# A change to a kernel

A Trainium2 kernel in raw Bass. Each change is traced through the code before it is run; then its result is given, and at the end why.

## The inputs

From the reference program:

~~~python
D_MODEL = 1024
BATCH = 1
SEQ = 1024
DEPTH = 1
N_META = 16
CHUNK = 64
GDN_HEADS = 8
GDN_DK = 128
GDN_DV = 128
GDN_CONV = 4
RET_HEADS = 4
RET_DK = 256
RET_DV = 256
D_FF = 2816
FFN_CONV = 3
ROPE_BASE = 10000.0
EPS = 1e-6
GDN_QK = GDN_HEADS * GDN_DK
GDN_V = GDN_HEADS * GDN_DV
RET_QK = RET_HEADS * RET_DK
RET_V = RET_HEADS * RET_DV
IN_WIDTHS = (GDN_QK, GDN_QK, GDN_V, GDN_V, GDN_HEADS, GDN_HEADS,
             RET_QK, RET_QK, RET_V, RET_V, D_MODEL, D_MODEL)
D_IN = sum(IN_WIDTHS)
SPLIT_IDX = tuple(int(i) for i in np.cumsum(IN_WIDTHS)[:-1])
kernel_name = 'hybrid_gdn_retention_convffn_meta'
_drawn_inputs = setup_inputs
def setup_inputs(seed: int = 0) -> dict:
    key = jax.random.key(seed)
    ks = jax.random.split(key, 16)
    f32 = jnp.float32
    nrm = lambda k, shape, s: jax.random.normal(k, shape, f32) * s
    dt = jnp.exp(jax.random.uniform(ks[6], (DEPTH, GDN_HEADS), f32, math.log(1e-3), math.log(1e-1)))
    return {
        'x': nrm(ks[0], (BATCH, SEQ, D_MODEL), 1.0),
        'meta': nrm(ks[1], (N_META, D_MODEL), 1.0),
        'norm1': 1.0 + nrm(ks[2], (DEPTH, D_MODEL), 0.02),
        'w_in': nrm(ks[3], (DEPTH, D_MODEL, D_IN), D_MODEL ** -0.5),
        'gdn_conv_w': nrm(ks[4], (DEPTH, GDN_CONV, 2 * GDN_QK + GDN_V), GDN_CONV ** -0.5),
        'gdn_a_log': jnp.log(jax.random.uniform(ks[5], (DEPTH, GDN_HEADS), f32, 1.0, 16.0)),
        'gdn_dt_bias': dt + jnp.log(-jnp.expm1(-dt)),
        'gdn_norm': 1.0 + nrm(ks[7], (DEPTH, GDN_DV), 0.02),
        'w_out': nrm(ks[8], (DEPTH, D_MODEL, D_MODEL), D_MODEL ** -0.5),
        'norm2': 1.0 + nrm(ks[9], (DEPTH, D_MODEL), 0.02),
        'w_ffn_up': nrm(ks[10], (DEPTH, D_MODEL, 2 * D_FF), D_MODEL ** -0.5),
        'ffn_conv_w': nrm(ks[11], (DEPTH, FFN_CONV, 2 * D_FF), FFN_CONV ** -0.5),
        'ffn_conv_b': nrm(ks[12], (DEPTH, 2 * D_FF), 0.02),
        'w_ffn_down': nrm(ks[13], (DEPTH, D_FF, D_MODEL), D_FF ** -0.5),
        'norm_f': 1.0 + nrm(ks[14], (D_MODEL,), 0.02),
    }
def setup_inputs(seed=0):
    import zlib
    import numpy as np
    out = dict(_drawn_inputs(seed))
    spreads = {}
    factors = {'norm1': 3.116, 'gdn_norm': 8.0, 'norm2': 10.973, 'ffn_conv_b': 22.117, 'norm_f': 23.601}
    for name, (base, spread) in spreads.items():
        noise = np.random.default_rng([zlib.crc32(name.encode()), seed]).standard_normal(out[name].shape)
        drawn = base * np.exp(spread * noise) if base else spread * noise
        out[name] = __import__('jax').numpy.asarray(drawn.astype(out[name].dtype))
    for name, factor in factors.items():
        out[name] = (out[name] * factor).astype(out[name].dtype)
    return out
~~~

## The kernel

This version passes the check below. Parts that the changes do not touch are left out, as marked.

~~~python
import math
from contextlib import ExitStack
import numpy as np
import concourse.bass as bass
from concourse import mybir
F32 = mybir.dt.float32
F32R = mybir.dt.float32r
ACT = mybir.ActivationFunctionType
ALU = mybir.AluOpType
AX = mybir.AxisListType
SB_BASE, SB_BYTES = 16512, 212832
P = 128
D = 1024
KC = D // P
# ... lines 15 to 19 left out
T = FRONT + META + SEQ
# ... lines 21 to 23 left out
N3 = T // 3
GH = 8
RH = 4
# ... lines 27 to 29 left out
GCONV = 4
FCONV = 3
EPS = 1e-6
SLOTS = 2
# ... lines 34 to 47 left out
PAR_GCONV = 0
PAR_N1 = PAR_GCONV + GCONV * 24
# ... lines 50 to 55 left out
PAR_A = PAR_FCONV
# ... lines 57 to 63 left out
C_BELOW = C_UPTO + P
C_L5 = C_BELOW + P
C_RDEC = C_L5 + 64
C_RROW = C_RDEC + RH * CH
C_RCOL = C_RROW + RH * CH
C_BLK = C_RCOL + RH
# ... lines 70 to 72 left out
BATCH = 4
NBATCH = 3
B32 = 32
INV_STEPS = 2 + 2 * (B32 - 1)
Q_EPS = EPS * P * P
def shape_constants():
    c = np.zeros((P, C_W_ALL), np.float64)
    i = np.arange(P)
    c[:, C_ID:C_ID + P] = np.eye(P)
# ... lines 82 to 84 left out
    c[:, C_BLK:C_BLK + 4] = i[:, None] // B32 == np.arange(4)[None, :]
    upto = i[:, None] <= i[None, :]
# ... lines 87 to 94 stand in the diff
        dec = np.where(upto, np.exp(np.minimum(i[None, :] - i[:, None], CH) * lg[h]), 0) * scale
        c[:, C_RDEC + CH * h:C_RDEC + CH * h + CH] = dec
        c[:, C_RROW + CH * h:C_RROW + CH * h + CH] = np.exp((i[None, :] + 1) * lg[h])
        c[:, C_RCOL + h] = np.exp((CH - 1 - i) * lg[h]) * scale
    half = HALF
    inv = (1.0 / (np.float32(10000.0) ** (np.arange(half, dtype=np.float32) / np.float32(half)))).astype(np.float32)
    pos = np.arange(META + SEQ, dtype=np.float32)
    ang = (pos[None, :] * inv[:, None]).astype(np.float32).astype(np.float64)
    rope = np.zeros((P, 2, T))
    rope[:, :, FRONT:] = np.stack([np.cos(ang), np.sin(ang)], 1)
    return c.astype(np.float32), rope.astype(np.float32)
def project_block(pe, psum, bank, wh, wl, xh, xl, k, col, n):
    for part, (w, x) in enumerate(((wh, xh), (wh, xl), (wl, xh))):
        for j in range(3):
            mm = pe.matmul(psum[:, bank + j, 0:n], w[:, k, :], x[:, k, col + n * j:col + n * j + n],
                           start=(k == 0 and part == 0), stop=(k == KC - 1 and part == 2))
    return mm
def project(pe, psum, bank, wh, wl, xh, xl, col, n, block_ready=None):
# ... lines 113 to 115 left out
        mm = project_block(pe, psum, bank, wh, wl, xh, xl, k, col, n)
    return mm
def project_two(pe, psum, wh, wl, xh, xl, col, n, block_ready, done, bank=0, by=1):
    for k in range(KC):
        pe.wait_ge(block_ready, k + 1)
        for s in range(SLOTS):
            mm = project_block(pe, psum, bank + 3 * s, wh[s], wl[s], xh, xl, k, col, n)
            if k == KC - 1:
                mm.then_inc(done, by)
def front_plan():
    plan = []
    add = plan.append
# ... lines 128 to 285 left out
def program(nc, io, sc, out):
    with ExitStack() as ctx:
# ... lines 288 to 294 left out
        def sem(name):
            return ctx.enter_context(nc.semaphore("f1_" + name))
        psum = ctx.enter_context(nc.psum_tensor("a_psum", [P, 8, 512], F32))
        arena = ctx.enter_context(nc.sbuf_tensor("arena", [P, SB_BYTES // 4], F32))
        xh = sb("xh", [P, KC, T], F32R)
        xl = sb("xl", [P, KC, T], F32R)
        w_raw = sb("w_raw", [P, KC, P])
        wh = [sb(f"w_hi{s}", [P, KC, P], F32R) for s in range(SLOTS)]
        wl = [sb(f"w_lo{s}", [P, KC, P], F32R) for s in range(SLOTS)]
        post = [sb(f"post{s}", [P, T]) for s in range(5)]
        par = sb("a_par", [P, PAR_A])
# ... lines 306 to 309 left out
        ones_r = sb("ones_r", [P, P], F32R)
# ... lines 311 to 314 left out
        ext = sb("ext", [P, 10 * 1024 + 512])
        post += [sb(f"post{s}", [P, T]) for s in (5, 6)]
        o_hi, o_lo = sb("o_hi", [P, GH, P], F32R), sb("o_lo", [P, GH, P], F32R)
# ... lines 318 to 327 left out
        raw, acc, st = post[0:2], post[2], post[3:5]
# ... lines 329 to 334 left out
        def erow(at, n=1024):
            return tile8(ext[:, at:at + n])
# ... lines 337 to 342 left out
        zero, rms = ext[:, 0:1024], ext[:, 6144:6144 + T]
        grows = ext[0:NCH * GH, 3200:3328]
        rope = ext[:, 1024:1024 + 2 * T].rearrange("p (a t) -> p a t", a=2)
        abT = y[0:2 * GH, 0:2, :].rearrange("p k t -> p (k t)")[:, 0:TW]
        rkd, rv, rqd, r_osq, r_ro, r_ost = (yrow(n) for n in range(6))
        xtmp, diag = y[:, 6, 0:256], yrow(7)
        r_in = erow(0, 3072)
        rS = ext[:, 3072:5120].rearrange("p (h a e) -> p h a e", h=RH, a=2)
        rsc = erow(5120, 512)
        mg, mk, md = (erow(0), erow(1024)), (erow(2048), erow(3072)), (brow(5), brow(6))
        comp, mb, xb, xc, xt = (ext[:, 5632 + 1024 * n:6656 + 1024 * n] for n in range(5))
# ... lines 354 to 370 stand in the diff
        stored = [sem(f"stored{s}") for s in range(2)]
        d_rope, d_conv, a_silu = (sem(n) for n in ("d_rope", "d_conv", "a_silu"))
        pe_ab, ab_step, rows_out, grow_stored = (sem(n) for n in (
            "pe_ab", "ab_step", "rows_out", "grow_stored"))
# ... lines 375 to 382 stand in the diff
            "mk_ld", "mg_ld", "m_st", "xc_ld", "q_ld", "k_ld"))
        v_ld, g_ld, m_ld, p_exp, p_q2, d_z = (sem(n) for n in ("v_ld", "g_ld", "m_ld", "p_exp", "p_q2", "d_z"))
        d_dec, a_dec, a_eg, p_qd, pe_qk, d_attn, pe_q5, d_q5, pe_r5, d_x5, pe_t6, a_x6, pe_q6, a_q6, pe_r6, d_x6 = (
            sem(n) for n in ("d_dec", "a_dec", "a_eg", "p_qd", "pe_qk", "d_attn", "pe_q5", "d_q5", "pe_r5", "d_x5",
                             "pe_t6", "a_x6", "pe_q6", "a_q6", "pe_r6", "d_x6"))
        pe_tv, d_vb, pe_tk, d_kd, pe_kS, d_R, pe_T, a_v, pe_o, a_osq, a_osh, d_osl, pe_su, d_S, pe_oss, a_oln = (
            sem(n) for n in ("pe_tv", "d_vb", "pe_tk", "d_kd", "pe_kS", "d_R", "pe_T", "a_v", "pe_o", "a_osq", "a_osh",
                             "d_osl", "pe_su", "d_S", "pe_oss", "a_oln"))
        a_oro, d_on, oa_st = (sem(n) for n in ("a_oro", "d_on", "oa_st"))
        a_sig, d_gate, o_ld, yb_ld, yb_st = (sem(n) for n in ("a_sig", "d_gate", "o_ld", "yb_ld", "yb_st"))
        h_in, y_high, y_split, h_added, squared, summed, ss_ready, rms2, x2_hi, x2_split = (sem(n) for n in (
            "h_in", "y_high", "y_split", "h_added", "squared", "summed", "ss_ready", "rms2", "x2_hi", "x2_split"))
        f_evac, conv, silu, prod, act_hi, act_lo, d_in, d_hi, d_lo, down, added = (sem(n) for n in (
            "f_evac", "conv", "silu", "prod", "act_hi", "act_lo", "d_in", "d_hi", "d_lo", "down", "added"))
        o_sqd, o_sum, o_ss, o_rms, out_d, out_st = (sem(n) for n in (
# ... lines 398 to 400 left out
        def const(at, n):
            return cst[:, at:at + n]
        ident, ones = const(C_ID, P), const(C_ONES, P)
        eps, epsq = const(C_EPS, 1), const(C_EPSQ, 1)
        def third(buf, j):
            return buf[:, N3 * j:N3 * j + N3]
        def heads(g):
            return slice(4 * g, 4 * g + 4)
        def four(bank):
            return psum[:, bank, :].rearrange("p (h c) -> p h c", c=P)
# ... lines 411 to 418 stand in the diff
            return tab.rearrange("p (o c) -> p o c", o=1)
        def col(tab):
# ... lines 421 to 423 left out
        sq, ssq, rbc = (post[0][:, 0:C_W], post[1][:, 0:C_W]), post[3][:, 0:C_W], post[4][:, 0:C_W]
        f_raw, f_acc = [x[:, 0:C_W] for x in post[0:2]], [x[:, 0:SEQ] for x in post[2:4]]
        o_sqb, o_sum2, o_sq7 = ([x[:, 512 * n:512 * n + 512] for n in range(2)] for x in post[0:3])
# ... lines 427 to 441 left out
        def _(sp):
# ... lines 443 to 450 left out
            for step in plan:
# ... lines 452 to 523 left out
                elif kind == "dl_g":
# ... lines 525 to 529 left out
                    sp.dma_start(dg.rearrange("p h c -> p (h c)"), sc["grow"][c * GH:c * GH + GH, :].rearrange(
                        "(o h) c -> o (h c)", o=1).broadcast_to((P, 1024))).then_inc(g_ld, 16)
                elif kind == "dl_a":
# ... lines 533 to 535 left out
                    elif c == 1:
                        sp.wait_ge(d_rosl, NCH)
# ... lines 538 to 542 left out
                elif kind == "dl_x":
                    c = a[0]
                    if c == 0:
# ... lines 546 to 554 stand in the diff
                        sp.wait_ge(pe_q6, c - 1)
# ... lines 556 to 562 stand in the diff
                        sp.wait_ge(pe_tv, c)
                    else:
                        stored_up_to(T_ZB - 1)
                        sp.wait_ge(d_ron, NCH)
# ... lines 567 to 616 left out
        def _(pe):
# ... lines 618 to 621 left out
            for step in plan:
                kind, a = step[0], step[1:]
                if kind == "proj":
# ... lines 625 to 630 left out
                    else:
                        pe.wait_ge(evac, 3 * T_AB - 3 if t == T_K and j < 2 else u - 1)
# ... lines 633 to 637 left out
                    mm.then_inc(units_done, 1)
                elif kind == "proj3":
                    t = a[0]
                    pe.wait_ge(w_lo, t + 1)
                    for k in range(KC):
                        if t == T_AB:
                            pe.wait_ge(x_split, KC + k + 1)
                        mm = project_block(pe, psum, 2 + 3 * (t - T_AB + 1), wh[t % 2], wl[t % 2], xh, xl, k, 0, N3)
                        if t < T_AB and k < KC - 1:
# ... lines 647 to 659 stand in the diff
                        for c in range(NCH):
                            mm = pe.transpose(psum[:, 7, c * 2 * GH:(c + 1) * 2 * GH],
                                              abT[:, c * CH:c * CH + CH], ident[0:2 * GH, 0:2 * GH])
                        mm.then_inc(pe_ab, 1)
                    elif a[0] == 1:
                        pe.wait_ge(ab_step, 12)
                        pe.matmul(psum[:, 7, 144:216], const(C_TRIU, P), gates[:, :, LOG_G], start=True, stop=True)
# ... lines 667 to 695 left out
                elif kind == "r_out":
# ... lines 697 to 699 left out
                    pe.wait_ge(d_ron, c)
                    if c:
                        pe.wait_ge(p_rqd, c + 1)
                        pe.wait_ge(d_rS, 4 * c)
# ... lines 704 to 712 left out
                    mm.then_inc(pe_ro, 1)
                elif kind == "r_ss":
# ... lines 715 to 723 stand in the diff
                    pe.wait_ge(d_rkd, c + 1)
                    if half:
                        pe.wait_ge(d_rS, 4 * c + 2)
                    for h in range(2 * half, 2 * half + 2):
# ... lines 728 to 730 left out
                        mm.then_inc(pe_rst, 1)
# ... lines 732 to 741 left out
                elif kind == "qk":
# ... lines 743 to 748 left out
                    elif c == 1:
                        pe.wait_ge(d_attn, 2)
                    else:
                        pe.wait_ge(d_ron, NCH)
                    for g in range(2):
                        for h in range(4 * g, 4 * g + 4):
                            mm = pe.matmul(four(4 + g)[:, h % 4, seen(c)], dk[c % 2][:, h, :], dq[c % 2][:, h, seen(c)],
                                           start=True, stop=True)
# ... lines 757 to 780 stand in the diff
                    for h in range(GH):
                        mm = pe.transpose(psum[0:64, 4, h * 64:h * 64 + 64], dxt[c % 2][0:64, h, 0:64],
                                          ident[0:64, 0:64])
                    mm.then_inc(pe_t6, 1)
                elif kind == "l6q":
# ... lines 786 to 792 stand in the diff
                    c = a[0]
# ... lines 794 to 801 stand in the diff
                    pe.wait_ge(v_ld, 16 * (c + 1))
                    if c:
# ... lines 804 to 807 left out
                elif kind == "tk":
# ... lines 809 to 811 left out
                    else:
                        pe.wait_ge(a_roln, NCH)
# ... lines 814 to 948 left out
        def _(act):
# ... lines 950 to 955 left out
            def split_high(t):
                act.wait_ge(*w_seen(t))
                if t >= 2:
                    act.wait_ge(units_done, 3 * (t - 2) + 3)
                act.activation(wh[t % 2][:, :, :], wr(t), ACT.Copy).then_inc(w_hi, 1)
            def y_highs(n):
# ... lines 962 to 964 left out
                act.activation(y_hi[:, n - 8, :], acc[:, 0:C_W], ACT.Copy).then_inc(y_high, 1)
            for step in plan:
                kind, a = step[0], step[1:]
                if kind == "intro":
                    table(LNEXP)
                    split_high(0)
                    act.wait_ge(params_in, 16)
                    for k in range(KC):
                        act.wait_ge(x_in[(k + 2) // 2 if k > 1 else k], 32 if k > 1 else 16)
                        act.activation(xh[:, k, :], y[:, k, :], ACT.Copy, scale=par[:, PAR_N1 + k:PAR_N1 + k + 1]
                                       ).then_inc(x_hi, 1)
# ... lines 976 to 997 stand in the diff
                elif kind == "proj":
                    t, j = a
                    u = 3 * t + j
                    act.wait_ge(units_done, u + 1)
                    src = psum[:, u % 2, 0:N3]
                    if t < T_AB:
                        if j == 0:
                            act.wait_ge(d_rope, 6 * (t // 2) - (3 if t % 2 == 0 else 1))
                        dst = third(raw[t % 2], j)
# ... lines 1007 to 1074 left out
                elif kind == "r_trv":
# ... lines 1076 to 1078 left out
                    act.wait_ge(pe_rst, 4 * c)
                    act.activation(rv.rearrange("p h c -> p (h c)"), two_banks(2), ACT.Copy).then_inc(a_rv, 1)
                elif kind == "r_out":
                    c = a[0]
# ... lines 1083 to 1090 stand in the diff
                    act.wait_ge(pe_rss, c + 1)
                    act.wait_ge(d_ron, c)
                    act.activation(r_ro[:, 0:4, :], four(6), ACT.Ln, bias=eps, scale=1.0 / 256).then_inc(a_roln, 1)
                    act.wait_ge(a_roln, c + 1)
                    act.activation(r_ro[:, 0:4, :], r_ro[:, 0:4, :], ACT.Exp, scale=-0.5).then_inc(a_roro, 1)
# ... lines 1096 to 1100 left out
                elif kind == "comp":
                    c = a[0]
                    act.wait_ge(d_m, 2 * c + 2)
                    act.wait_ge(d_tin, c // BATCH)
                    into = comp.rearrange("p (s a h) -> p s a h", s=B32, a=BATCH)
                    for b in range(4):
                        rows_ = slice(B32 * b, B32 * b + B32)
                        act.activation(into[rows_, :, c % BATCH, :], md[c % 2][rows_, :, rows_].rearrange("p h s -> p s h"),
                                       ACT.Copy).then_inc(a_comp, 1)
# ... lines 1110 to 1120 left out
                    act.wait_ge(d_dec, 2 * c + 2)
                    act.activation(at[c % 2], at[c % 2], ACT.Exp).then_inc(a_dec, 1)
# ... lines 1123 to 1135 stand in the diff
                    for g in range(2):
                        act.wait_ge(pe_T, 2 * c + g + 1)
                        act.wait_ge(pe_o, 2 * c)
                        act.wait_ge(pe_su, 2 * c)
                        act.activation(vnew[:, heads(g), :], four(6 + g), ACT.Copy).then_inc(a_v, 1)
                elif kind == "o":
                    c = a[0]
                    act.wait_ge(oa_st, 16 * c)
                    for g in range(2):
                        act.wait_ge(pe_o, 2 * c + g + 1)
                        act.activation(o_ro[:, heads(g), :], four(2 + g), ACT.Square).then_inc(a_osq, 1)
                    act.wait_ge(d_z, c + 1)
                    act.wait_ge(pe_oss, c)
                    act.activation(o_hi[:, :, :], o_sq[c % 2], ACT.Copy).then_inc(a_osh, 1)
# ... lines 1150 to 1215 left out
            def square(m, half):
                act.wait_ge(added, 8 * FT + 8 * (half - 2) + m + 1)
                into = o_sum2[half] if m == 0 else o_sq7[half] if m == KC - 1 else o_sqb[m % 2]
# ... lines 1219 to 1238 left out
        def _(dve):
            def split_low(t):
                dve.wait_ge(w_hi, t + 1)
                dve.tensor_tensor(wl[t % 2][:, :, :], wr(t), wh[t % 2][:, :, :].bitcast(F32),
                                  ALU.subtract).then_inc(w_lo, 1)
            def y_lows(n):
                dve.wait_ge(y_high, n - 7)
                dve.tensor_tensor(y_lo[:, n - 8, :], acc[:, 0:C_W], y_hi[:, n - 8, :].bitcast(F32),
                                  ALU.subtract).then_inc(y_split, 1)
            for step in plan:
                kind, a = step[0], step[1:]
# ... lines 1250 to 1255 stand in the diff
                                                 in1=xh[:, k, :].bitcast(F32), op0=ALU.mult,
# ... lines 1257 to 1266 stand in the diff
                    if i == 0:
                        dve.wait_ge(rope_in, 16)
                        dve.wait_ge(rms_ready, 4)
                        for n in range(2):
                            dve.tensor_tensor(rope[:, n, :], rope[:, n, :], rms, ALU.mult).then_inc(d_fold, 1)
                        dve.wait_ge(d_fold, 2)
                    dve.wait_ge(evac, 6 * i + 6)
                    dve.wait_ge(d_rope, 6 * i)
                    dve.tensor_tensor(acc[:, :], raw[0][:, :], cos, ALU.mult).then_inc(d_rope, 1)
                    dve.tensor_tensor(spare[0][:, :], raw[1][:, :], sin, ALU.mult).then_inc(d_rope, 1)
                    dve.tensor_tensor(spare[1][:, :], raw[0][:, :], sin, ALU.mult).then_inc(d_rope, 1)
                    dve.wait_ge(d_rope, 6 * i + 2)
                    dve.wait_ge(stored[0], 16 * i)
                    dve.tensor_tensor(st[0][:, :], acc[:, :], spare[0][:, :], ALU.subtract).then_inc(d_rope, 1)
                    dve.wait_ge(d_rope, 6 * i + 4)
                    dve.tensor_tensor(acc[:, :], raw[1][:, :], cos, ALU.mult).then_inc(d_rope, 1)
# ... lines 1283 to 1295 stand in the diff
                        dve.wait_ge(normed, k + 1)
                        dve.tensor_tensor(xl[:, k, :], y[:, k, :], xh[:, k, :].bitcast(F32),
                                          ALU.subtract).then_inc(x_split, 1)
                    dve.wait_ge(x_split, 2 * KC)
                    dve.memset(abT[:, 0:LEAD], 0.0).then_inc(x_split, 1)
                elif kind == "conv":
# ... lines 1302 to 1305 left out
                    dve.wait_ge(evac, 3 * t + 3)
# ... lines 1307 to 1316 left out
                elif kind == "ab":
# ... lines 1318 to 1337 left out
                    elif a[0] == 1:
# ... lines 1339 to 1341 left out
                        dve.tensor_tensor(gates[:, :, KDEC], psum[:, 7, 216:288].rearrange("p (c g) -> p c g", c=NCH),
                                          gcum[:, :].rearrange("p (c g) -> p c g", c=NCH),
                                          ALU.subtract).then_inc(ab_step, 1)
                elif kind == "r_sc":
# ... lines 1346 to 1348 left out
                    dve.tensor_tensor(rsc[:, :, seen(c)], four(7)[:, :, seen(c)],
                                      const(C_RDEC, RH * CH).rearrange("p (h c) -> p h c", h=RH)[:, :, seen(c)],
                                      ALU.mult).then_inc(d_rsc, 1)
                elif kind == "r_trk" and a[0] + 1 < NCH:
                    c = a[0]
                    dve.wait_ge(pe_rtk, c + 1)
                    dve.wait_ge(pe_rst, 4 * c)
                    dve.tensor_tensor(rkd.rearrange("p (h a) c -> p h (a c)", a=2),
                                      two_banks(2).rearrange("p (h c) -> p h c", h=RH),
# ... lines 1358 to 1365 stand in the diff
                    dve.wait_ge(ob_st, 16 * c)
                    dve.tensor_tensor(r_ost.rearrange("p (h e) c -> p h e c", e=2),
                                      two_banks(4).rearrange("p (h e c) -> p h e c", e=2, c=CH),
                                      r_ro[:, 0:4, :].rearrange("p h (o c) -> p h o c", o=1).broadcast_to((P, RH, 2, CH)),
                                      ALU.mult).then_inc(d_ron, 1)
                elif kind == "r_st":
                    c, half = a
                    for h in range(2 * half, 2 * half + 2):
                        keep = math.exp(CH * math.log(1.0 - 2.0 ** (-5.0 - h)))
                        s_all = rS[:, h, :, :].rearrange("p a e -> p (a e)")
                        dve.wait_ge(pe_rst, 4 * c + h + 1)
                        dve.wait_ge(pe_ro, c + 1)
                        if c == 0:
                            dve.tensor_copy(s_all, psum[:, 2 + h % 2, :]).then_inc(d_rS, 1)
# ... lines 1380 to 1424 left out
                elif kind == "dec":
# ... lines 1426 to 1431 left out
                    dve.tensor_tensor(at[c % 2], dg, col(gcum[:, c * GH:c * GH + GH]).broadcast_to((P, GH, CH)),
                                      ALU.subtract).then_inc(d_dec, 1)
                    dve.wait_ge(d_dec, 2 * c + 1)
                    dve.tensor_tensor(at[c % 2], at[c % 2], row(const(C_UPTO, P)).broadcast_to((P, GH, CH)),
                                      ALU.min).then_inc(d_dec, 1)
                elif kind == "qk":
                    c = a[0]
                    dve.wait_ge(a_dec, c + 1)
                    for g in range(2):
                        dve.wait_ge(pe_qk, 2 * c + g + 1)
                        dve.tensor_tensor(at[c % 2][:, heads(g), :], four(4 + g), at[c % 2][:, heads(g), :],
# ... lines 1443 to 1460 stand in the diff
                    dve.tensor_copy(dxt[c % 2][0:64, :, 64:128],
                                    psum[0:64, 4, :].rearrange("p (h c) -> p h c", c=64)).then_inc(d_x6, 1)
# ... lines 1463 to 1640 left out
            for m in range(KC):
                finish(1, m)
# ... lines 1643 to 1654 stand in the diff
                    c = a[0]
                    if c == 0:
# ... lines 1657 to 1662 left out
                    pool.tensor_tensor(md[c % 2], mg[c % 2], col(gcum[:, c * GH:c * GH + GH]).broadcast_to((P, GH, CH)),
                                       ALU.subtract).then_inc(p_prep, 1)
# ... lines 1665 to 1677 left out
                elif kind == "inv":
# ... lines 1679 to 1685 left out
                    for j in range(j0, j1):
# ... lines 1687 to 1693 left out
                        pool.tensor_tensor(xbv[:, j + 1:B32, 0:cols_], xbv[:, j + 1:B32, 0:cols_], prod,
                                           ALU.subtract).then_inc(p_inv, 1)
                elif kind == "expand":
                    c = a[0]
                    if c < 2:
                        pool.wait_ge(pe_ro, NCH)
                        pool.wait_ge(d_rS, 4 * (NCH - 1))
                        pool.wait_ge(d_tout, 2 * NBATCH)
# ... lines 1702 to 1715 stand in the diff
                        for n in range(2):
                            pool.wait_ge(m_st[n], 16 * (NCH // 2))
# ... lines 1718 to 1740 left out
def layer(nc, io, out):
    sc = {
        "mix": nc.dram_tensor("mix_scratch", (S_N, P, TW), F32, kind="Internal").ap(),
        "oa": nc.dram_tensor("oa_scratch", (GH, P, TW), F32, kind="Internal").ap(),
        "ob": nc.dram_tensor("ob_scratch", (GH, P, TW), F32, kind="Internal").ap(),
        "yb": nc.dram_tensor("yb_scratch", (GH, P, C_W), F32, kind="Internal").ap(),
        "grow": nc.dram_tensor("grow_scratch", (NCH * GH, P), F32, kind="Internal").ap(),
        "m": nc.dram_tensor("m_scratch", (NCH, P, GH, P), F32, kind="Internal").ap(),
        "x": nc.dram_tensor("x_scratch", (NBATCH, P, 1024), F32, kind="Internal").ap(),
        "xt": nc.dram_tensor("xt_scratch", (NBATCH, P, 1024), F32, kind="Internal").ap(),
    }
    program(nc, io, sc, out)
def layouts(inputs):
    def tiles(w, starts, narrow=None):
        blocks = w.reshape(KC, P, -1)
# ... lines 1756 to 1764 left out
    par = np.concatenate([a["gdn_conv_w"][0].reshape(GCONV * 24, P).T, a["norm1"][0].reshape(KC, P).T,
# ... lines 1766 to 1791 left out
~~~

## The check

Each version is built for the chip and then run in the instruction-level simulator with its race detector on. The run must end, and the outputs must be finite and agree with the reference within bounds. A version can fail by a data race, a semaphore race, a deadlock, NaN or inf, wrong values, a read of memory that it has not written, or a refusal by the build. The simulator fills memory that was never written with NaN and refuses most reads of bytes that still belong to an earlier tile.

## Change 1, to the kernel above

~~~diff
--- before.py
+++ after.py
@@ -87,8 +87,7 @@
     c[:, C_TRIU:C_TRIU + P] = upto
     c[:, C_UPTO:C_UPTO + P] = np.where(upto, 0, -1e30)
     c[:, C_BELOW:C_BELOW + P] = np.where(i[None, :] < i[:, None], 0, 1e30)
-    odd = np.array([m for m in range(P) if (m // B32) % 2])
-    c[:, C_L5:C_L5 + 64] = -1.0 * (i[:, None] // B32 == odd[None, :] // B32 - 1)
+    c[:, C_L5:C_L5 + 64] = -1.0 * (i[:, None] // B32 == i[None, 0:64] // B32)
     lg = np.log(1.0 - 2.0 ** (-5.0 - np.arange(RH)))
     scale = (2 * HALF) ** -0.5
     for h in range(RH):
@@ -354,17 +353,18 @@
         mbv, xbv = (x.rearrange("p (a b) -> p a b", a=B32) for x in (mb, xb))
         dk, dq, dv, dg, at = (yrow(0), yrow(1)), (yrow(2), yrow(3)), yrow(4), yrow(5), (yrow(6), yrow(7))
         o_sq, o_ro = (brow(5), brow(4)), brow(6)
-        dm, dx, dxt = erow(0), erow(1024), (erow(2048), erow(3072))
+        dm5, dm6, dxe, dx, dxt = ext[:, 0:512], ext[64:128, 512:1024], ext[:, 1024:1536], ext[0:64, 1536:2048], (erow(2048), erow(3072))
+        dm5, dm6, dxe, dx = (x.rearrange("p (h c) -> p h c", c=64) for x in (dm5, dm6, dxe, dx))
         vb, kd = (erow(4096), erow(5120)), (erow(6144), erow(7168))
         vnew, S = erow(8192), erow(9216)
-        dQ = ext[:, 10240:10752].rearrange("p (h c) -> p h c", c=64)
+        dQ = ext[0:64, 10240:10752].rearrange("p (h c) -> p h c", c=64)
         dxc = [cst[:, C_RDEC + 512 * n:C_RDEC + 512 * n + 512].rearrange("p (a h s) -> p a h s", a=2, h=GH)
                for n in range(2)]
         consts_in, params_in, rope_in, zero_set, zero_done = (sem(n) for n in (
             "consts_in", "params_in", "rope_in", "zero_set", "zero_done"))
         x_in = [sem(f"x_in{n}") for n in range(5)]
-        a_xsq, p_xss, pe_xss, rms_ready, normed, x_hi, x_split = (sem(n) for n in (
-            "a_xsq", "p_xss", "pe_xss", "rms_ready", "normed", "x_hi", "x_split"))
+        a_xsq, d_xss, pe_xss, rms_ready, normed, x_hi, x_split = (sem(n) for n in (
+            "a_xsq", "d_xss", "pe_xss", "rms_ready", "normed", "x_hi", "x_split"))
         w_in = [sem(f"w_in{s}") for s in range(3)]
         w_hi, w_lo, units_done, evac, pe_x15, d_fold = (sem(n) for n in (
             "w_hi", "w_lo", "units_done", "evac", "pe_x15", "d_fold"))
@@ -375,8 +375,8 @@
         r_ld, p_rqd, pe_rsc, d_rsc, pe_rtk, pe_rtv, d_rkd, a_rv, pe_ro, a_rosq, a_rosh, d_rosl = (sem(n) for n in (
             "r_ld", "p_rqd", "pe_rsc", "d_rsc", "pe_rtk", "pe_rtv", "d_rkd", "a_rv", "pe_ro", "a_rosq", "a_rosh",
             "d_rosl"))
-        pe_rss, a_roln, a_roro, d_ron, ob_st, pe_rst, d_rS = (sem(n) for n in (
-            "pe_rss", "a_roln", "a_roro", "d_ron", "ob_st", "pe_rst", "d_rS"))
+        pe_rss, a_roln, a_roro, d_ron, ob_st, pe_rst, d_rS, d_rosum = (sem(n) for n in (
+            "pe_rss", "a_roln", "a_roro", "d_ron", "ob_st", "pe_rst", "d_rS", "d_rosum"))
         p_prep, a_dn, pe_kk, d_nk, d_m, a_nk, a_comp, d_tin, p_inv, d_tout, x_st = (sem(n) for n in (
             "p_prep", "a_dn", "pe_kk", "d_nk", "d_m", "a_nk", "a_comp", "d_tin", "p_inv", "d_tout", "x_st"))
         mk_ld, mg_ld, m_st, xc_ld, q_ld, k_ld = ([sem(f"{n}{s}") for s in range(2)] for n in (
@@ -411,8 +411,6 @@
         XSS = ((0, 0, 20, 532), (1, 0, 532, 1044), (2, 348, 0, 20))
         def two_banks(bank):
             return psum[:, bank:bank + 2, :].rearrange("p b c -> p (b c)")
-        def odd32(x, g):
-            return x[:, heads(g), :].rearrange("p h (n t b) -> p (h n) t b", t=2, b=B32)[:, :, 1, :]
         def seen(c):
             return slice(CH - B32, CH) if c == 0 else slice(0, CH)
         def row(tab):
@@ -546,9 +544,10 @@
                         sp.wait_ge(x_st, 32 * NBATCH)
                     if c >= 2:
                         sp.wait_ge(p_exp, 2 * c - 3)
-                    for n, name in enumerate(("x", "xt")):
-                        sp.dma_start(dxc[c % 2][:, n, :, :], sc[name][c // BATCH, :, 256 * (c % BATCH):256 * (c % BATCH) + 256]
-                                     ).then_inc(xc_ld[c % 2], 16)
+                    cols = slice(256 * (c % BATCH), 256 * (c % BATCH) + 256)
+                    sp.dma_start(dxc[c % 2][0:64, 0, :, :], sc["x"][c // BATCH, :, cols].rearrange(
+                        "(n t s) c -> t n s c", t=2, s=B32)[0]).then_inc(xc_ld[c % 2], 16)
+                    sp.dma_start(dxc[c % 2][:, 1, :, :], sc["xt"][c // BATCH, :, cols]).then_inc(xc_ld[c % 2], 16)
                 elif kind == "dl_m":
                     c = a[0]
                     if c > 1:
@@ -556,7 +555,9 @@
                     else:
                         for n in range(2):
                             sp.wait_ge(m_st[n], 16 * (NCH // 2))
-                    sp.dma_start(dm, sc["m"][c]).then_inc(m_ld, 16)
+                    sp.dma_start(dm5.rearrange("p h (n b) -> p (h n) b", b=B32), sc["m"][c].rearrange(
+                        "p h (n t b) -> p t (h n) b", t=2, b=B32)[:, 0, :, :]).then_inc(m_ld, 16)
+                    sp.dma_start(dm6[:, :, :], sc["m"][c][64:128, :, 0:64]).then_inc(m_ld, 16)
                 elif kind == "dl_v":
                     c = a[0]
                     if c:
@@ -647,13 +648,25 @@
                             mm.then_inc(pe_x15, 1)
                     mm.then_inc(units_done, 3)
                 elif kind == "intro":
-                    pe.wait_ge(w_lo, 2)
-                    project_two(pe, psum, wh, wl, xh, xl, 0, N3, x_split, units_done, 2, 3)
+                    pe.wait_ge(w_lo, 1)
+                    def first_two(s, ks):
+                        for k in ks:
+                            pe.wait_ge(x_split, k + 1)
+                            mm = project_block(pe, psum, 2 + 3 * s, wh[s], wl[s], xh, xl, k, 0, N3)
+                            if k == KC - 1:
+                                mm.then_inc(units_done, 3)
+                    for k in range(KC // 2):
+                        first_two(0, (k,))
+                        if k == 0:
+                            pe.wait_ge(w_lo, 2)
+                        first_two(1, (k,))
+                    first_two(0, range(KC // 2, KC))
                     pe.wait_ge(consts_in, 16)
-                    pe.wait_ge(p_xss, KC - 1)
+                    pe.wait_ge(d_xss, KC - 1)
                     for bank, at0, c0, c1 in XSS:
                         mm = pe.matmul(psum[:, bank, at0:at0 + c1 - c0], ones, post[4][:, c0:c1], start=True, stop=True)
                     mm.then_inc(pe_xss, 1)
+                    first_two(1, range(KC // 2, KC))
                 elif kind == "ab":
                     if a[0] == 0:
                         pe.wait_ge(evac, 3 * T_AB + 3)
@@ -715,9 +728,8 @@
                     c = a[0]
                     pe.wait_ge(d_rosl, c + 1)
                     pe.wait_ge(a_roln, c)
-                    for n, (buf, e) in enumerate(((o_hi, 0), (o_hi, 1), (o_lo, 0), (o_lo, 1))):
-                        mm = pe.matmul(psum[:, 6, :], ones_r[:, :], buf[:, e::2, :], start=(n == 0), stop=(n == 3))
-                    mm.then_inc(pe_rss, 1)
+                    pe.matmul(psum[:, 6, :], ones_r[:, :], o_hi[:, 0:4, :], start=True, stop=False)
+                    pe.matmul(psum[:, 6, :], ones_r[:, :], o_lo[:, 0:4, :], start=False, stop=True).then_inc(pe_rss, 1)
                 elif kind == "r_st":
                     c, half = a
                     pe.wait_ge(a_rv, c + 1)
@@ -757,24 +769,21 @@
                         mm.then_inc(pe_qk, 1)
                 elif kind == "l5q":
                     c = a[0]
-                    pe.wait_ge(m_ld, 16 * c)
+                    pe.wait_ge(m_ld, 32 * c)
                     pe.wait_ge(p_exp, 2 * c)
-                    for g in range(2):
-                        pe.wait_ge(d_attn, 2 * c + g + 1)
-                        for h in range(4 * g, 4 * g + 4):
-                            rhs = dxt[c % 2][:, h, :].rearrange("p (n t b) -> p n t b", t=2, b=B32)[:, :, 1, :]
-                            out = psum[:, 4 + g, (h % 4) * 64:(h % 4) * 64 + 64].rearrange("p (n b) -> p n b", b=B32)
-                            mm = pe.matmul(out, dm[:, h, :], rhs, start=True, stop=True)
-                        mm.then_inc(pe_q5, 1)
+                    pe.wait_ge(d_attn, 2 * c + 2)
+                    for h in range(GH):
+                        odd = dxt[c % 2][:, h, :].rearrange("p (n t b) -> p t n b", t=2, b=B32)[:, 1, :, :]
+                        out = psum[0:64, 4, h * 64:h * 64 + 64].rearrange("p (n b) -> p n b", b=B32)
+                        mm = pe.matmul(out, dm5[:, h, :], odd, start=True, stop=True)
+                    mm.then_inc(pe_q5, 1)
                 elif kind == "l5r":
                     c = a[0]
                     pe.wait_ge(p_exp, 2 * c + 1)
-                    for g in range(2):
-                        pe.wait_ge(d_q5, 2 * c + g - 1)
-                        for h in range(4 * g, 4 * g + 4):
-                            mm = pe.matmul(psum[:, 4 + g, 256 + (h % 4) * 64:256 + (h % 4) * 64 + 64], dx[:, h, :],
-                                           dQ[:, h, :], start=True, stop=True)
-                        mm.then_inc(pe_r5, 1)
+                    pe.wait_ge(d_q5, c)
+                    for h in range(GH):
+                        mm = pe.matmul(psum[0:64, 5, h * 64:h * 64 + 64], dxe[0:64, h, :], dQ[:, h, :], start=True, stop=True)
+                    mm.then_inc(pe_r5, 1)
                 elif kind == "l6t":
                     c = a[0]
                     pe.wait_ge(d_x5, 2 * c)
@@ -786,7 +795,7 @@
                     c = a[0]
                     pe.wait_ge(d_x5, 2 * c)
                     for h in range(GH):
-                        mm = pe.matmul(psum[0:64, 5, h * 64:h * 64 + 64], dm[64:128, h, 0:64],
+                        mm = pe.matmul(psum[0:64, 5, h * 64:h * 64 + 64], dm6[:, h, :],
                                        dxt[c % 2][64:128, h, 64:128], start=True, stop=True)
                     mm.then_inc(pe_q6, 1)
                 elif kind == "l6r":
@@ -794,8 +803,7 @@
                     pe.wait_ge(a_x6, c)
                     pe.wait_ge(a_q6, c)
                     for h in range(GH):
-                        mm = pe.matmul(psum[0:64, 4, h * 64:h * 64 + 64], dx[0:64, h, 0:64], dQ[0:64, h, :], start=True,
-                                       stop=True)
+                        mm = pe.matmul(psum[0:64, 4, h * 64:h * 64 + 64], dx[:, h, :], dQ[:, h, :], start=True, stop=True)
                     mm.then_inc(pe_r6, 1)
                 elif kind == "tv":
                     c = a[0]
@@ -976,22 +984,23 @@
                         if k == 0:
                             split_high(1)
                         if k >= 4:
-                            act.wait_ge(p_xss, k - 4 if k > 4 else 1)
+                            act.wait_ge(d_xss, k - 4 if k > 4 else 1)
                         act.activation(post[k % 4][:, :], y[:, k, :], ACT.Square).then_inc(a_xsq, 1)
                     act.wait_ge(consts_in, 16)
                     act.activation(ones_r[:, :], ones, ACT.Copy)
+                    split_high(2)
+                    def first_two(s):
+                        act.wait_ge(units_done, 3 * s + 3)
+                        act.activation(raw[s][:, :].rearrange("p (b c) -> p b c", b=3),
+                                       psum[:, 2 + 3 * s:5 + 3 * s, 0:N3], ACT.Copy).then_inc(evac, 3)
                     act.wait_ge(pe_xss, 1)
                     for bank, at0, c0, c1 in XSS:
                         act.activation(rms[:, c0:c1], psum[:, bank, at0:at0 + c1 - c0], ACT.Ln, bias=eps,
                                        scale=1.0 / D).then_inc(rms_ready, 1)
                     act.wait_ge(rms_ready, 3)
                     act.activation(rms, rms, ACT.Exp, scale=-0.5).then_inc(rms_ready, 1)
-                    split_high(2)
-                    act.wait_ge(p_xss, KC - 1)
-                    for s in range(2):
-                        act.wait_ge(units_done, 3 * s + 3)
-                        act.activation(raw[s][:, :].rearrange("p (b c) -> p b c", b=3),
-                                       psum[:, 2 + 3 * s:5 + 3 * s, 0:N3], ACT.Copy).then_inc(evac, 3)
+                    first_two(0)
+                    first_two(1)
                 elif kind == "split":
                     if a[0] >= 3:
                         split_high(a[0])
@@ -1083,8 +1092,8 @@
                     act.wait_ge(pe_ro, c + 1)
                     act.wait_ge(pe_rss, c)
                     act.activation(r_osq.rearrange("p h c -> p (h c)"), two_banks(4), ACT.Square).then_inc(a_rosq, 1)
-                    act.wait_ge(a_rosq, c + 1)
-                    act.activation(o_hi[:, :, :], r_osq, ACT.Copy).then_inc(a_rosh, 1)
+                    act.wait_ge(d_rosum, c + 1)
+                    act.activation(o_hi[:, 0:4, :], r_osq[:, 0::2, :], ACT.Copy).then_inc(a_rosh, 1)
                 elif kind == "r_ss":
                     c = a[0]
                     table(LNEXP)
@@ -1123,13 +1132,13 @@
                 elif kind == "l6t":
                     c = a[0]
                     act.wait_ge(pe_t6, c)
-                    act.activation(dx[0:64, :, 0:64], psum[0:64, 4, :].rearrange("p (h c) -> p h c", c=64),
+                    act.activation(dx[:, :, :], psum[0:64, 4, :].rearrange("p (h c) -> p h c", c=64),
                                    ACT.Copy).then_inc(a_x6, 1)
                 elif kind == "l6q":
                     c = a[0]
                     act.wait_ge(pe_q6, c)
-                    act.wait_ge(pe_r5, 2 * c)
-                    act.activation(dQ[0:64, :, :], psum[0:64, 5, :].rearrange("p (h c) -> p h c", c=64), ACT.Copy,
+                    act.wait_ge(pe_r5, c)
+                    act.activation(dQ[:, :, :], psum[0:64, 5, :].rearrange("p (h c) -> p h c", c=64), ACT.Copy,
                                    scale=-1.0).then_inc(a_q6, 1)
                 elif kind == "tr":
                     c = a[0]
@@ -1250,6 +1259,12 @@
                 if kind == "intro":
                     split_low(0)
                     dve.wait_ge(params_in, 16)
+                    def sum_squares(k):
+                        dve.wait_ge(a_xsq, k + 1)
+                        if k > 1:
+                            dve.wait_ge(d_xss, k - 1)
+                        dve.tensor_tensor(post[4][:, :], post[4][:, :] if k > 1 else post[0][:, :], post[k % 4][:, :],
+                                          ALU.add).then_inc(d_xss, 1)
                     for k in range(KC):
                         dve.wait_ge(x_hi, k + 1)
                         dve.scalar_tensor_tensor(out=xl[:, k, :], in0=y[:, k, :], scalar=par[:, PAR_N1 + k:PAR_N1 + k + 1],
@@ -1257,10 +1272,20 @@
                                                  op1=ALU.subtract).then_inc(x_split, 1)
                         if k == 0:
                             split_low(1)
+                        if k > 1:
+                            sum_squares(k - 1)
+                    sum_squares(KC - 1)
                     split_low(2)
                 elif kind == "split":
                     if a[0] >= 3:
                         split_low(a[0])
+                    if a[0] in (5, 7, 9, 11):
+                        for k in range(a[0] - 5, a[0] - 3):
+                            dve.wait_ge(x_split, k + 1)
+                            dve.wait_ge(a_xsq, k + 1)
+                            dve.scalar_tensor_tensor(out=y[:, k, :], in0=y[:, k, :],
+                                                     scalar=par[:, PAR_N1 + k:PAR_N1 + k + 1], in1=rms, op0=ALU.mult,
+                                                     op1=ALU.mult).then_inc(normed, 1)
                 elif kind == "rope":
                     i = a[0]
                     cos, sin = rope[:, 0, :], rope[:, 1, :]
@@ -1283,13 +1308,6 @@
                     dve.wait_ge(d_rope, 6 * i + 5)
                     dve.wait_ge(stored[1], 16 * i)
                     dve.tensor_tensor(st[1][:, :], acc[:, :], spare[1][:, :], ALU.add).then_inc(d_rope, 1)
-                    if i in (1, 2):
-                        for k in range(4 * i - 4, 4 * i):
-                            dve.wait_ge(x_split, k + 1)
-                            dve.wait_ge(a_xsq, k + 1)
-                            dve.scalar_tensor_tensor(out=y[:, k, :], in0=y[:, k, :],
-                                                     scalar=par[:, PAR_N1 + k:PAR_N1 + k + 1], in1=rms, op0=ALU.mult,
-                                                     op1=ALU.mult).then_inc(normed, 1)
                 elif kind == "proj3" and a[0] < T_AB:
                     for k in range(KC):
                         dve.wait_ge(x_hi, KC + k + 1)
@@ -1358,8 +1376,11 @@
                                       col(const(C_RCOL, RH)).broadcast_to((P, RH, 256)), ALU.mult).then_inc(d_rkd, 1)
                 elif kind == "r_out":
                     c = a[0]
+                    dve.wait_ge(a_rosq, c + 1)
+                    dve.tensor_tensor(r_osq[:, 0::2, :], r_osq[:, 0::2, :], r_osq[:, 1::2, :], ALU.add).then_inc(d_rosum, 1)
                     dve.wait_ge(a_rosh, c + 1)
-                    dve.tensor_tensor(o_lo[:, :, :], r_osq, o_hi[:, :, :].bitcast(F32), ALU.subtract).then_inc(d_rosl, 1)
+                    dve.tensor_tensor(o_lo[:, 0:4, :], r_osq[:, 0::2, :], o_hi[:, 0:4, :].bitcast(F32),
+                                      ALU.subtract).then_inc(d_rosl, 1)
                 elif kind == "r_ss":
                     c = a[0]
                     dve.wait_ge(a_roro, c + 1)
@@ -1443,18 +1464,17 @@
                                           ALU.mult).then_inc(d_attn, 1)
                 elif kind == "l5q":
                     c = a[0]
-                    for g in range(2):
-                        dve.wait_ge(pe_q5, 2 * c + g - 1)
-                        dve.wait_ge(pe_r6, c - 1)
-                        dve.tensor_tensor(dQ[:, heads(g), :], psum[:, 4 + g, 0:256].rearrange("p (h c) -> p h c", h=4),
-                                          row(const(C_L5, 64)).broadcast_to((P, 4, 64)), ALU.mult).then_inc(d_q5, 1)
+                    dve.wait_ge(pe_q5, c)
+                    dve.wait_ge(pe_r6, c - 1)
+                    dve.tensor_tensor(dQ[:, :, :], psum[0:64, 4, :].rearrange("p (h c) -> p h c", c=64),
+                                      row(const(C_L5, 64)[0:64, :]).broadcast_to((64, GH, 64)), ALU.mult).then_inc(d_q5, 1)
                 elif kind == "l5r":
                     c = a[0]
-                    for g in range(2):
-                        dve.wait_ge(pe_r5, 2 * c + g - 1)
-                        dve.tensor_tensor(odd32(dxt[c % 2], g), odd32(dxt[c % 2], g),
-                                          psum[:, 4 + g, 256:512].rearrange("p (n b) -> p n b", b=B32),
-                                          ALU.add).then_inc(d_x5, 1)
+                    dve.wait_ge(pe_r5, c)
+                    for n in range(2):
+                        dve.tensor_copy(dxt[c % 2][64 * n:64 * n + B32, :, 64 * n + B32:64 * n + 64],
+                                        psum[B32 * n:B32 * n + B32, 5, :].rearrange("p (h n c) -> p h n c", n=2, c=B32)[:, :, n, :]
+                                        ).then_inc(d_x5, 1)
                 elif kind == "l6r":
                     c = a[0]
                     dve.wait_ge(pe_r6, c)
@@ -1643,12 +1663,6 @@
         @block.gpsimd
         def _(pool):
             pool.memset(zero, 0.0).then_inc(zero_set, 1)
-            for k in range(1, KC):
-                pool.wait_ge(a_xsq, k + 1)
-                if k > 1:
-                    pool.wait_ge(p_xss, k - 1)
-                pool.tensor_tensor(post[4][:, :], post[4][:, :] if k > 1 else post[0][:, :], post[k % 4][:, :],
-                                   ALU.add).then_inc(p_xss, 1)
             for step in plan:
                 kind, a = step[0], step[1:]
                 if kind == "m_load":
@@ -1702,14 +1716,14 @@
                     else:
                         pool.wait_ge(pe_T, 2 * (c - 1))
                     pool.wait_ge(xc_ld[c % 2], 32 * (c // 2 + 1))
-                    for n, into in ((1, dxt[c % 2]), (0, dx)) if c else ((1, dxt[0]),):
+                    for n, into, blocks in ((1, dxt[c % 2], 4), (0, dxe, 2)) if c else ((1, dxt[0], 4),):
                         if n == 0:
-                            pool.wait_ge(pe_r6, c - 1)
+                            pool.wait_ge(pe_r5, c - 1)
                         pool.tensor_tensor(into.rearrange("p h (b s) -> p h b s", s=B32),
                                            dxc[c % 2][:, n, :, :].rearrange("p h (o s) -> p h o s", o=1).broadcast_to(
-                                               (P, GH, 4, B32)),
-                                           const(C_BLK, 4).rearrange("p (o b e) -> p o b e", o=1, e=1).broadcast_to(
-                                               (P, GH, 4, B32)), ALU.mult).then_inc(p_exp, 1)
+                                               (P, GH, blocks, B32)),
+                                           const(C_BLK, blocks).rearrange("p (o b e) -> p o b e", o=1, e=1).broadcast_to(
+                                               (P, GH, blocks, B32)), ALU.mult).then_inc(p_exp, 1)
                 elif kind == "qk":
                     c = a[0]
                     if c == 0:
~~~

### Trace

**Step 1: the hunks in order.**
- C_L5 becomes a 64-column mask over packed blocks.
- `dm`, `dx` split into `dm5`, `dm6`, `dxe`, `dx`; `dQ` shrinks to 64 partitions.
- `p_xss` becomes `d_xss`; `d_rosum` is new; `odd32` goes.
- SP `dl_x`: the "x" load covers `dxc[..][0:64, 0]`. SP `dl_m`: two DMAs, m_ld +32.
- PE intro: slots interleave for k 0..3, slot 0 finishes, XSS runs, slot 1 finishes.
- PE `r_ss`: two matmuls, bank 6. PE `l5q`, `l5r`, `l6q`, `l6r`: banks 4 and 5, partitions 0:64, pe_q5 and pe_r5 +1 per chunk.
- ACT intro reorders split_high(2) and the evacuations; `r_out` copies 4 rows; `l6t`, `l6q` use the new views.
- DVE: `sum_squares`; `normed` moves to splits 5, 7, 9, 11; `r_out` adds pairs; `l5q`, `l5r` rewritten.
- Pool: square sums removed; `expand` writes `dxe`.

**Step 2: intro sums on DVE and ACT.** ACT writes `post[k % 4]`, waiting at k=4 for d_xss 1, k=5 for 1, k=6 for 2, k=7 for 3. `sum_squares(1)` reads post[0] and post[1] (d_xss 1), `sum_squares(2)` reads post[2] (2), `sum_squares(3)` reads post[3] (3). Every overwrite follows its reader.
Is there a cycle? d_xss 1 comes in DVE trip k=2, needing x_hi 3 and a_xsq 2. d_xss 3 comes in trip k=4, needing x_hi 5 and a_xsq 4. ACT has issued these before its own waits. The last call gives 7 = KC-1, which PE awaits. The accumulator's read after write is covered by `dve.wait_ge(d_xss, k - 1)`.

**Step 3: PE intro.** w_lo 1 covers wh[0] and wl[0]; w_lo 2 is awaited before slot 1. Slot 0 uses banks 2,3,4, slot 1 banks 5,6,7, with start only at k=0 part 0. XSS writes bank 2 at columns 348:368 with start=True. The Trainium skill's PSUM page says start clears the written-bits of the whole bank, so would it break an open group? `first_two(0, range(KC // 2, KC))` stands before XSS, so slot 0's group has ended. The open group of slot 1 is in banks 5 to 7, untouched by XSS banks 0, 1, 2.
ACT reads banks 0..2 after pe_xss while PE writes banks 5..7: different banks. PE's next projection unit 6 waits rms_ready 3, and rms_ready reaches 3 only after ACT has finished the rms reads.

**Step 4: ACT reorder.** split_high(2) waits units_done 3 and overwrites wh[0], whose readers ended with slot 0. units_done 3 does not depend on split_high(2). DVE's split_low(2) waits w_hi 3, so wl[0] is also free.
The removed `act.wait_ge(p_xss, KC - 1)` guarded raw[0], raw[1] = post[0], post[1]. Now ACT waits pe_xss 1, and PE waited d_xss 7 before it. The order holds through PE.

**Step 5: moved normed work.** It reads `rms`, whose wait `dve.wait_ge(rms_ready, 4)` stands in rope 0. Split 5 waits for w_hi 6, which follows units_done 12, far along after the first pair; the plan that puts rope 0 ahead of split 5 is left out. Waits on x_split and a_xsq protect y from its readers. The four splits produce 2 each, total 8, as before. The second pass waits `normed, k + 1`; T_AB is not printed, but all tiles below it go through rope and the two retention 1024-wide groups give 16, so split 11 comes early enough. Whether a left-out line reuses ext 6144.. before split 11 is not shown; the printed overlays there belong to later stages.

**Step 6: retention sums.** ACT squares into r_osq and signals a_rosq. DVE adds rows 1::2 into 0::2 and signals d_rosum. ACT waits d_rosum c+1, copies into o_hi[0:4], signals a_rosh. DVE waits that, which also orders its own earlier write, and forms o_lo. The next Square waits pe_rss c, which follows d_rosl c. Row 2h+e sums to head h, matching `four(6)`. The chain has no loop.

**Step 7: loads.** m source view: h stride 128, n stride 64, mergeable; result [128,16,32], even blocks, equal to the destination shape. PE waits 32*c, right for two DMAs per chunk from c=1. Reuse waits pe_q6 c-1, later on PE than every read of dm5 or dm6.
The x load has 2*32 rows of 256 against 64 partitions of 256: 16384 elements each, same order; the destination keeps its partitions in dim 0. The former load also paired [128,8,32] with [128,256], so unlike ranks build. xc_ld still gains 32.

**Step 8: unwritten bytes in expand?** Pool reads `dxc[c % 2][:, 0]` on 128 partitions, but only 0:64 are loaded. Partitions 64:128 hold C_RDEC (slot 0) or C_RROW (slot 1), 512 columns each, filled for all P by the constants and finite. C_BLK columns 0,1 are zero there, and PE reads only `dxe[0:64, h, :]`. The stale values never reach a result.

**Step 9: level 5 at c=1.** p_exp: 1 after c=0, then 2 and 3; l5q waits 2, l5r waits 3. `d_attn, 4` means DVE has read banks 4 and 5 before PE writes either. Out is [64,2,32] from dm5 [128,64] and odd columns [128,2,32]. DVE waits pe_q5 1, masks bank 4 into dQ, gives d_q5 1. PE l5r writes bank 5, pe_r5 1. DVE copies partitions 32n..32n+31 to 64n..64n+31, columns 64n+32..64n+63, giving d_x5 2.
Are the values right? Packed block n is even block 2n in rows and odd block 2n+1 in columns. The mask keeps equal packed blocks, exactly the old `odd // B32 - 1` pairs. The old add landed on zeros of a block diagonal, so a copy is equal. The shift 32 to 64 starts on a quadrant; the Vector page's hold model treats input and output quadrants separately, so it costs at most a hold.

**Step 10: level 6 and reuse.** l6t and l6q wait d_x5 2c, so DVE has left banks 4 and 5. ACT writes dx after pe_t6 c, behind the previous l6r on PE. Its first write to ext 1536:2048 comes through p_exp 3, pe_r5 and d_x5, hence behind Pool's expand waits for the older r_in tile. At c=2 these are 2, 1 and 1; at c=NCH-1 the formulas stay the same. dm6 and the dxt operand both start at partition 64.

**Step 11: weighing.** No printed line gives a fault. The riskiest access is Pool's full-width read of half-loaded `dxc`, closed by the constants under it and `dxe[0:64, h, :]`. Next is the second start in bank 2, closed by slot 0 finishing first. Remaining doubt lies in left-out lines: the plan order for rms, and any unseen wait on pe_r5, pe_q5 or p_xss. The forecast is a pass.

Verdict before the run: it passes the check (chance of passing: 84 in 100).

### Result

The version passed the check. It also gave the right result on a Trainium2 chip.

## Why change 1 passed

A near version failed with a data race:

~~~text
PsumBankConflict: PSUM bank conflict (core 0): Activation READ(a_psum) and the earlier PE WRITE(a_psum) both use PSUM bank 2, partitions 0-31, and nothing orders them: the earlier instruction is PE instruction #111 and engine Activation is only synchronized with PE instructions through #108.
Prior Instruction I-1018 :  PE Matmult out=[dt.float32@a_psum_set+1372:[[4096, 128], [1, 20]]] in=[dt.float32@post4_60_set:[[1044, 128], [1, 20]], dt.float32@a_cst_63_set+128:[[1738, 128], [1, 128]]] start_tensor_calc=True stop_tensor_calc=True tile_size=(128, 128) tile_position=(0, 0)  update:S[f1_pe_xss]++1
[cut]
~~~

From that version to this one:

~~~diff
--- before.py
+++ after.py
@@ -994,6 +994,4 @@
                         act.activation(raw[s][:, :].rearrange("p (b c) -> p b c", b=3),
                                        psum[:, 2 + 3 * s:5 + 3 * s, 0:N3], ACT.Copy).then_inc(evac, 3)
-                    act.wait_ge(d_xss, KC - 1)
-                    first_two(0)
                     act.wait_ge(pe_xss, 1)
                     for bank, at0, c0, c1 in XSS:
@@ -1002,4 +1000,5 @@
                     act.wait_ge(rms_ready, 3)
                     act.activation(rms, rms, ACT.Exp, scale=-0.5).then_inc(rms_ready, 1)
+                    first_two(0)
                     first_two(1)
                 elif kind == "split":
~~~

The place most easily broken is PSUM bank 2. Slot 0's projection fills its columns 0 to 347, and the third `XSS` entry, `(2, 348, 0, 20)`, writes columns 348 to 367. The changed PE order issues that matmul after slot 0's last `units_done` increment. `act.wait_ge(units_done, 3 * s + 3)` with s = 0 therefore says nothing about it, yet the evacuation reads `psum[:, 2:5, 0:N3]`.

This version runs `first_two(0)` only after `act.wait_ge(pe_xss, 1)`, and the increment sits on the last of the three `XSS` matmuls, the bank 2 one. While ACT then reads banks 2 to 4, PE's rest of slot 1 uses banks 5 to 7.

The near version called `first_two(0)` before that wait, behind `d_xss`, which orders the DVE sums and not PE's `XSS` matmuls, and behind its own `units_done` wait, which reaches only slot 0's last matmul. Its message names an Activation read and PE instruction #111, whose output is 20 columns wide and which updates `f1_pe_xss`; Activation was synchronized only through #108. The first two `XSS` entries are 512 wide and in banks 0 and 1, so neither is the one named.

The rule, from the PSUM skill page and the message: two engines on one bank and quadrant collide even at disjoint columns, so an order is needed.

The bank's start flag is harmless, since slot 0's group has ended.

The trace in hindsight. The forecast was right. Step 3 came closest: it found slot 0 finished before the second start in bank 2. It checked only the rms reads ("ACT reads banks 0..2 after pe_xss") and never asked whether `first_two(0)`, reading banks 2 to 4, could meet the XSS write. Step 4 found the `pe_xss` wait, but used it for `raw`, not for PSUM. Step 11 ranked Pool's half-loaded `dxc` read as riskiest. Step 5 rested on left-out plan order, an unprinted `T_AB` and a guess about tile groups. The pass settles for the simulator the doubts on rms order and on unseen waits on `pe_r5`, `pe_q5` and `p_xss`; the chip result was right too.

To carry over. When a change moves matmuls between a projection's last increment and its evacuation, check every bank they write against the banks the evacuation reads, whole bank and not columns, and find the wait that covers the later matmul.
